# A change to a kernel

A Trainium2 kernel in Tile. Each change is traced through the code before it is run; then its result is given, and at the end why.

## The inputs

From the reference program:

~~~python
D_MODEL = 2048
BATCH = 1
SEQ = 256
DEPTH = 1
MEM_TOKENS = 256
ML_HEADS = 6
ML_DQK = 128
ML_DV = 256
ML_CONV = 4
ML_CHUNK = 64
RET_HEADS = 6
RET_DQK = 128
RET_DV = 256
RET_CHUNK = 64
XA_HEADS = 4
XA_DH = 256
ROPE_BASE = 10000.0
EPS = 1e-6
N_BRANCH = 3
ML_QK = ML_HEADS * ML_DQK
ML_V = ML_HEADS * ML_DV
RET_QK = RET_HEADS * RET_DQK
RET_V = RET_HEADS * RET_DV
XA_W = XA_HEADS * XA_DH
IN_SIZES = (ML_QK, ML_QK, ML_V, ML_V, ML_V, ML_HEADS, ML_HEADS,
            RET_QK, RET_QK, RET_V, RET_V, XA_W, XA_W, N_BRANCH * D_MODEL)
N_IN = sum(IN_SIZES)
kernel_name = "hybrid_mlstm_retention_memxattn_gated"
_drawn_inputs = setup_inputs
def setup_inputs(seed: int = 0) -> dict:
    key = jax.random.key(seed)
    ks = jax.random.split(key, 17)
    f32 = jnp.float32
    def nrm(k, shape, scale):
        return jax.random.normal(k, shape, f32) * scale
    x = nrm(ks[0], (BATCH, SEQ, D_MODEL), 1.0)
    mem = nrm(ks[1], (BATCH, MEM_TOKENS, D_MODEL), 1.0)
    positions = jnp.broadcast_to(jnp.arange(SEQ, dtype=jnp.int32), (BATCH, SEQ))
    ln_g = 1.0 + nrm(ks[2], (DEPTH, D_MODEL), 0.02)
    mem_ln_g = 1.0 + nrm(ks[3], (DEPTH, D_MODEL), 0.02)
    w_in = nrm(ks[4], (DEPTH, D_MODEL, N_IN), D_MODEL ** -0.5)
    f_off = sum(IN_SIZES[:6])
    b_in = nrm(ks[5], (DEPTH, N_IN), 0.01)
    b_in = b_in.at[:, f_off:f_off + ML_HEADS].add(jnp.linspace(3.0, 6.0, ML_HEADS, dtype=f32))
    conv_w = nrm(ks[6], (DEPTH, ML_CONV, 2 * ML_QK), ML_CONV ** -0.5)
    conv_b = nrm(ks[7], (DEPTH, 2 * ML_QK), 0.01)
    ml_hnorm_g = 1.0 + nrm(ks[8], (DEPTH, ML_V), 0.02)
    ret_hnorm_g = 1.0 + nrm(ks[9], (DEPTH, RET_V), 0.02)
    w_mem_kv = nrm(ks[10], (DEPTH, D_MODEL, 2 * XA_W), D_MODEL ** -0.5)
    w_br_ml = nrm(ks[11], (DEPTH, ML_V, D_MODEL), ML_V ** -0.5)
    w_br_ret = nrm(ks[12], (DEPTH, RET_V, D_MODEL), RET_V ** -0.5)
    w_br_xa = nrm(ks[13], (DEPTH, XA_W, D_MODEL), XA_W ** -0.5)
    w_out = nrm(ks[14], (DEPTH, D_MODEL, D_MODEL), D_MODEL ** -0.5)
    final_g = 1.0 + nrm(ks[15], (D_MODEL,), 0.02)
    return {"x": x, "mem": mem, "positions": positions, "ln_g": ln_g, "mem_ln_g": mem_ln_g,
            "w_in": w_in, "b_in": b_in, "conv_w": conv_w, "conv_b": conv_b,
            "ml_hnorm_g": ml_hnorm_g, "ret_hnorm_g": ret_hnorm_g, "w_mem_kv": w_mem_kv,
            "w_br_ml": w_br_ml, "w_br_ret": w_br_ret, "w_br_xa": w_br_xa, "w_out": w_out,
            "final_g": final_g}
def setup_inputs(seed=0):
    import zlib
    import numpy as np
    out = dict(_drawn_inputs(seed))
    spreads = {}
    factors = {'ln_g': 3.907,
     'mem_ln_g': 30.419,
     'conv_b': 64.0,
     'ml_hnorm_g': 200.0,
     'ret_hnorm_g': 135.775,
     'final_g': 20.598}
    for name, (base, spread) in spreads.items():
        noise = np.random.default_rng([zlib.crc32(name.encode()), seed]).standard_normal(out[name].shape)
        drawn = base * np.exp(spread * noise) if base else spread * noise
        out[name] = __import__('jax').numpy.asarray(drawn.astype(out[name].dtype))
    for name, factor in factors.items():
        out[name] = (out[name] * factor).astype(out[name].dtype)
    return out
~~~

## The kernel

This version passes the check below. Parts that the changes do not touch are left out, as marked.

~~~python
import numpy as np
from contextlib import ExitStack
import concourse.bass as bass
import concourse.tile as tile
from concourse import mybir
from concourse._compat import with_exitstack
F32 = mybir.dt.float32
F32R = mybir.dt.float32r
I32 = mybir.dt.int32
AF = mybir.ActivationFunctionType
ALU = mybir.AluOpType
AX = mybir.AxisListType
PSUM = bass.MemoryType.PSUM
P = 128
D = 2048
T = 256
NKT = D // P
NML = 6
NXA = 4
EPS = 1e-6
NEG = -1e30
LA = 3
NSPLIT = 4
NRAW = 3
NWARM = 10
CST_W = NKT + 48 + 12 * 3 + 1 + 64 + P + T
def _cols():
    qk, v = 768, 1536
    o_mlq = 0
    o_mlk = o_mlq + qk
    o_mlv = o_mlk + qk
    o_mlo = o_mlv + v
    o_mlz = o_mlo + v
    o_i = o_mlz + v
    o_f = o_i + 6
    o_rq = o_f + 6
    o_rk = o_rq + qk
    o_rv = o_rk + qk
    o_rz = o_rv + v
    o_xq = o_rz + v
    o_xz = o_xq + 1024
    o_g = o_xz + 1024
    def r(a, n):
        return list(range(a, a + n))
    ch = []
    for p in range(2):
        ch.append(("mk", p, "w_mem_kv", r(512 * p, 512)))
        ch.append(("mv", p, "w_mem_kv", r(1024 + 512 * p, 512)))
    for p in range(2):
        ch.append(("xq", p, "w_in", r(o_xq + 512 * p, 512)))
        ch.append(("xz", p, "w_in", r(o_xz + 512 * p, 512)))
        if p == 0:
            ch.append(("if", 0, "w_in", r(o_f, 6) + r(o_i, 6)))
    for c in range(4):
        ch.append(("g", (2, c), "w_in", r(o_g + 4096 + 512 * c, 512)))
    for c in range(4):
        ch.append(("br", (2, c), "w_br_xa", r(512 * c, 512)))
    for p in range(3):
        ch.append(("mqk", p, "w_in", r(o_mlq + 256 * p, 256) + r(o_mlk + 256 * p, 256)))
        ch.append(("mvv", p, "w_in", r(o_mlv + 512 * p, 512)))
        ch.append(("mo", p, "w_in", r(o_mlo + 512 * p, 512)))
        ch.append(("mz", p, "w_in", r(o_mlz + 512 * p, 512)))
    for c in range(4):
        ch.append(("g", (0, c), "w_in", r(o_g + 512 * c, 512)))
    for c in range(4):
        ch.append(("br", (0, c), "w_br_ml", r(512 * c, 512)))
    for p in range(3):
        ch.append(("rqk", p, "w_in", r(o_rq + 256 * p, 256) + r(o_rk + 256 * p, 256)))
        ch.append(("rvv", p, "w_in", r(o_rv + 512 * p, 512)))
        ch.append(("rz", p, "w_in", r(o_rz + 512 * p, 512)))
    for c in range(4):
        ch.append(("g", (1, c), "w_in", r(o_g + 2048 + 512 * c, 512)))
    for c in range(4):
        ch.append(("br", (1, c), "w_br_ret", r(512 * c, 512)))
    for c in range(3):
        ch.append(("out", c, "w_out", r(512 * c, 512)))
    for c in range(2):
        ch.append(("fin", c, "w_out", r(1536 + 256 * c, 256)))
    return ch
_ROWS = {"w_in": 2048, "w_mem_kv": 2048, "w_br_xa": 1024, "w_br_ml": 1536, "w_br_ret": 1536, "w_out": 2048}
class Job:
    def __init__(self, gen, deps=()):
        self.gen = gen
        self.deps = [d for d in deps if d is not None]
        self.done = False
    def ready(self):
        return all(d.done for d in self.deps)
    def step(self):
        try:
            next(self.gen)
        except StopIteration:
            self.done = True
class Background:
    def __init__(self):
        self.jobs = []
        self.turn = 0
    def add(self, gen, deps=()):
        j = Job(gen, deps)
        self.jobs.append(j)
        return j
    def step(self):
        act = [j for j in self.jobs if j.ready()][:2]
        if not act:
            return
        self.turn += 1
        j = act[self.turn % len(act)]
        j.step()
        if j.done:
            self.jobs.remove(j)
    def finish(self, jobs):
        while any(not j.done for j in jobs):
            self.step()
@with_exitstack
def body(ctx, tc, A, out):
    nc = tc.nc
    V, S, G, PE = nc.vector, nc.scalar, nc.gpsimd, nc.tensor
    sb = ctx.enter_context(tc.tile_pool(name="sb", bufs=1))
    pp = ctx.enter_context(tc.tile_pool(name="pp", bufs=1, space=PSUM))
    ctx.enter_context(tc.manual_schedule())
    names = {}
    def til(tag, shape, dt=F32, bufs=1):
        names[tag] = names.get(tag, 0) + 1
        return sb.tile(shape, dt, tag=tag, name=f"{tag}_{names[tag]}", bufs=bufs)
    def bank(tag="bg", bufs=4):
        names[tag] = names.get(tag, 0) + 1
        return pp.tile([P, 512], F32, tag=tag, name=f"{tag}_{names[tag]}", bufs=bufs)
    def stage(w=512):
        return til("st", [P, 512], bufs=4)[:, :w]
    def f32(ap):
        return ap.bitcast(F32)
    bg = Background()
    chunks = _cols()
    stream = []
    wi = 0
    aux = {6: [("ss", "mem", 0, 0)], 7: [("ss", "mem", 1, 1)], 10: [("xT", "x", 0, 0)], 11: [("xT", "x", 1, 1)],
           15: [("ss", "x", 0, 0)], 17: [("ss", "x", 1, 1)]}
    for ci, (kind, idx, wname, cols) in enumerate(chunks):
        if kind == "if":
            stream.append(("if", ci, 0))
            continue
        for kg in range(_ROWS[wname] * len(cols) // (P * D)):
            stream.append(("w", ci, kg, wi))
            wi += 1
    NS = len(stream)
    raws = {}
    halves = {}
    memG = til("memG", [P, NKT])
    S.dma_start(memG, A["mem_ln_g"])
    memraw = til("aTl", [P, NKT, T])
    ones = til("ones", [P, P])
    G.memset(ones, 1.0)
    nhalf = til("nhalf", [P, 4])
    G.memset(nhalf, -0.5)
    S.copy(til("warm", [P, 1]), ones[:, 0:1])
    wps = bank()
    for _ in range(NWARM):
        PE.matmul(wps[:, :P], lhsT=ones, rhs=ones, start=True, stop=True)
    memTh = til("mgd", [P, NKT, T], F32R)
    memTl = til("oT1", [P, NKT, T], F32R)
    scr = til("gs", [P, 16, 256])
    aux_buf = [til("oT2", [P, D]), scr[:, :8, :].rearrange("p a t -> p (a t)")]
    def dma(si):
        e = stream[si]
        t = til("raw", [P, D], bufs=NRAW)
        raws[si] = t
        if e[0] == "w" and e[3] == 6:
            nc.sync.dma_start(cst, A["cst"])
            nc.sync.dma_start(posi, A["positions"])
        if e[0] == "w" and e[3] == 20:
            bg.add(trig_job())
        if e[0] == "w" and e[3] == 40:
            nc.sync.dma_start(dret, A["dret"])
        if e[0] == "w":
            src = A["w"][e[3]]
            if si == 0:
                for k in range(4):
                    nc.sync.dma_start(memraw[:, k, :], A["memT"][:, k, :])
                    nc.sync.dma_start(t[:, k * 512:(k + 1) * 512], src[:, k * 512:(k + 1) * 512])
            elif si < NRAW:
                for k in range(2):
                    kt = 4 * si + 2 * k
                    nc.sync.dma_start(memraw[:, kt:kt + 2, :], A["memT"][:, kt:kt + 2, :])
                    nc.sync.dma_start(t[:, k * 1024:(k + 1) * 1024], src[:, k * 1024:(k + 1) * 1024])
            else:
                nc.sync.dma_start(t, src)
        elif e[0] == "if":
            nc.sync.dma_start(t, A["w_if"])
        if e[0] == "w":
            for x in aux.get(e[3], ()):
                src = A[x[1]][x[2]] if x[0] == "ss" else A["xT"][:, x[2] * D:(x[2] + 1) * D]
                nc.sync.dma_start(aux_buf[x[3]], src)
    for si in range(NRAW):
        dma(si)
    nc.sync.dma_start(memraw[:, 4 * NRAW:, :], A["memT"][:, 4 * NRAW:, :])
    cst = til("cst", [P, CST_W])
    off = [0]
    def part(w):
        off[0] += w
        return cst[:, off[0] - w:off[0]]
    xG, convw, convb = part(NKT), part(48).rearrange("p (b k) -> p b k", k=4), part(12)
    hg = {"ml_hnorm_g": part(12), "ret_hnorm_g": part(12)}
    bif, freq, ident, mask = part(1), part(64), part(P), part(T)
    posi = til("posi", [P, 2], I32)
    dret = til("dret", [P, NML, T])
    aTh = til("aTh", [P, NKT, T], F32R)
    aTl = til("aTl", [P, NKT, T], F32R)
    ssq = {n: til("ss_" + n, [P, 2]) for n in ("mem", "x")}
    rms = {n: til("r_" + n, [P, 2]) for n in ("mem", "x")}
    def split_act(h, l, src, g):
        S.activation(h, src, AF.Copy, bias=0.0, scale=g)
        V.scalar_tensor_tensor(l, src, g, f32(h), op0=ALU.mult, op1=ALU.subtract)
    def split_one(wh, wl, raw):
        S.copy(wh, raw)
        V.tensor_tensor(wl, raw, f32(wh), op=ALU.subtract)
    units, extra = [], []
    for si, e in enumerate(stream):
        if e[0] == "w":
            for x in aux.get(e[3], ()):
                extra.extend((x, i) for i in range(4 if x[0] == "xT" else 1))
        for hf in range(2):
            units.append((si, hf))
# ... lines 222 to 229 left out
        raw = raws[si]
# ... lines 231 to 250 left out
    def split_aux(e, hf):
        raw = aux_buf[e[3]]
        if e[0] == "ss":
            n, tb = e[1], e[2]
            S.activation(raw, raw, AF.Square, accum_out=ssq[n][:, tb:tb + 1])
            if tb == 1:
                V.tensor_scalar(ssq[n], ssq[n], 1.0 / D, EPS, op0=ALU.mult, op1=ALU.add)
                G.tensor_tensor(rms[n], ssq[n], nhalf[:, :2], op=ALU.pow)
        else:
            for k in range(2 * hf, 2 * hf + 2):
                kt = e[2] * 8 + k
                split_act(aTh[:, kt, :], aTl[:, kt, :], raw[:, k * T:(k + 1) * T], xG[:, kt:kt + 1])
    cosT = til("cosT", [P, 2, 64])
    sinT = til("sinT", [P, 2, 64])
    inv2pi = _inv2pi_parts()
    def trig_job():
        posf = til("posf", [P, 2])
        G.tensor_copy(posf, posi)
        ang, a1, a2, pr, fr, acc, it = (scr[:, 8 + i, :P] for i in range(7))
        a1, it = a1.bitcast(F32R), it.bitcast(I32)
        for tb in range(2):
            G.tensor_scalar(ang[:, tb * 64:(tb + 1) * 64], freq, posf[:, tb:tb + 1], None, op0=ALU.mult)
        yield
        yield
        S.copy(a1, ang)
        yield
        G.tensor_tensor(a2, ang, f32(a1), op=ALU.subtract)
        def wrap(x):
            G.tensor_copy(it, x)
            G.tensor_copy(fr, it)
            G.tensor_tensor(x, x, fr, op=ALU.subtract)
        yield
        first = True
        for c in reversed(inv2pi):
            for a in (a2, a1):
                if first:
                    G.tensor_scalar(acc, f32(a), c, None, op0=ALU.mult)
                    wrap(acc)
                    first = False
                else:
                    G.tensor_scalar(pr, f32(a), c, None, op0=ALU.mult)
                    wrap(pr)
                    G.tensor_tensor(acc, acc, pr, op=ALU.add)
                    wrap(acc)
                yield
                yield
        big = 12582912.0
        for dst, off in ((sinT, 0.0), (cosT, 0.25)):
            if off:
                yield
                G.tensor_scalar(acc, acc, off, None, op0=ALU.add)
            G.tensor_scalar(fr, acc, big, None, op0=ALU.add)
            G.tensor_scalar(fr, fr, big, None, op0=ALU.subtract)
            G.tensor_tensor(pr, acc, fr, op=ALU.subtract)
            G.tensor_scalar(pr, pr, 0.49999997, -0.49999997, op0=ALU.min, op1=ALU.max)
            yield
            yield
            S.activation(dst.rearrange("p a b -> p (a b)"), pr, AF.Sin, bias=0.0, scale=6.2831853)
        yield
    MT = til("MT", [P, T], F32R)
    sel = til("sel", [P, NML], F32R)
    cT = til("cT", [P, 2, P])
    enm = til("enm", [P, 2, NML])
    def gate_rows_job(psif):
        rows = iter([0, 1, 2, 3, 4, 5, 6, 7, 15])
        R = lambda: scr[:, next(rows), :]
        RT = R()
        G.memset(RT, 0.0)
        rb = bank()
        for tb in range(2):
            dg = stage(128)
            V.tensor_scalar(dg, ident, rms["x"][:, tb:tb + 1], None, op0=ALU.mult)
            PE.matmul(rb[:, tb * P:(tb + 1) * P], lhsT=ones, rhs=dg, start=True, stop=True)
        rbs = R()
        S.copy(rbs, rb[:, :T])
        fi = R()[:38]
        S.copy(fi, psif[64:102, :T])
        V.tensor_tensor(fi, fi, psif[:38, :T], op=ALU.add)
        V.tensor_tensor(fi, fi, rbs[:38], op=ALU.mult)
        V.tensor_scalar(fi, fi, bif[:38, 0:1], None, op0=ALU.add)
        yield
        f = fi[:6]
# ... lines 333 to 336 left out
        S.activation(e, e, AF.Exp, bias=0.0, scale=-1.0)
        u = R()[:6]
        V.tensor_scalar(u, e, 1.0, None, op0=ALU.add)
        ln = R()[:6]
        S.activation(ln, u, AF.Ln)
        V.tensor_scalar(u, u, 1.0, None, op0=ALU.subtract)
        V.tensor_tensor(e, e, u, op=ALU.subtract)
        yield
        V.tensor_tensor(ln, ln, e, op=ALU.add)
        lf = u
        V.scalar_tensor_tensor(lf, f, 0.0, ln, op0=ALU.min, op1=ALU.subtract)
        b = R()[:6]
        for tb in range(2):
            sl = slice(tb * P, (tb + 1) * P)
            V.tensor_tensor_scan(b[:, sl], ones[:6], lf[:, sl], 0.0, op0=ALU.mult, op1=ALU.add)
        a = RT[:6]
        V.tensor_tensor(a, ti, b, op=ALU.subtract)
        yield
        zero = R()
        G.memset(zero, 0.0)
        G.tensor_copy(MT, zero)
        V.tensor_tensor(sel, ident[:, 0:6], ident[:, 32:38], op=ALU.add)
        M = zero[:6]
        V.tensor_tensor_scan(M[:, :P], a[:, :P], a[:, :P], 0.0, op0=ALU.max, op1=ALU.max)
        mp = til("mp", [P, 1])[:6]
# ... lines 362 to 367 left out
        yield
        ps = bank()
        for tb in range(2):
            PE.transpose(ps[:, tb * P:(tb + 1) * P], RT[:, tb * P:(tb + 1) * P], ident)
        S.copy(cT.rearrange("p a b -> p (a b)"), ps[:, :T])
        S.activation(enm, cT[:, :, 64:70], AF.Exp)
        yield
    tr = {}
    vals = {}
    gz = {}
    jobs = {}
    outT = {}
    def evac(ps, bias, dst, r):
        V.scalar_tensor_tensor(dst, ps, r, bias, op0=ALU.mult, op1=ALU.add)
    def transposes_job(us, dst, off=0, tbs=(0, 1)):
        yield
        for tb in tbs:
            ps = bank()
            for j in range(4):
                PE.transpose(ps[:, j * P:(j + 1) * P], us[tb][:, j * P:(j + 1) * P], ident)
            S.copy(dst[:, :, off + tb * P:off + (tb + 1) * P], ps.rearrange("p (j t) -> p j t", j=4))
            yield
    def xa_core(h):
        p, hh = divmod(h, 2)
        kT, qT, v, z = tr["k", p], tr["q", p], vals["x", p], gz["x", p]
        ps = bank()
        for tb in range(2):
            for db in range(2):
# ... lines 396 to 400 left out
        V.tensor_scalar(nm, nm, 0.0625, None, op0=ALU.mult)
        pr = til("core", [P, 512], bufs=4)
        for tb in range(2):
# ... lines 404 to 407 left out
        ps = bank()
        for tb in range(2):
# ... lines 410 to 415 left out
        ps = bank()
        o = til("core", [P, 512], bufs=4)
        for tb in range(2):
# ... lines 419 to 422 left out
        for tb in range(2):
# ... lines 424 to 427 left out
    def out_transposes(o, h, g):
        ps = bank()
        for db in range(2):
            for tb in range(2):
                c = (db * 2 + tb) * P
                PE.transpose(ps[:, c:c + P], o[:, tb * T + db * P:tb * T + (db + 1) * P], ident)
        if g is None:
            hv, lv = (out_part(x, 2 * h, 2).rearrange("p a t -> p (a t)") for x in "hl")
            S.copy(hv, ps)
            V.tensor_tensor(lv, ps, f32(hv), op=ALU.subtract)
        else:
            for db in range(2):
                k = 2 * h + db
                split_act(out_part("h", k)[:, 0], out_part("l", k)[:, 0], ps[:, db * T:(db + 1) * T], g[:, k:k + 1])
        yield
    def conv_job(us, p):
        uT = til("q", [P, 4, 260])
        V.memset(uT[:, :, 0:3], 0.0)
        yield from transposes_job(us, uT, off=3)
        y = scr[:, 8:12, :]
        for j in range(4):
            blk = (0 if j < 2 else 6) + 2 * p + j % 2
            V.tensor_scalar(y[:, j, :], uT[:, j, 0:T], convw[:, blk, 0:1], convb[:, blk:blk + 1],
                            op0=ALU.mult, op1=ALU.add)
            for k in range(1, 4):
                V.scalar_tensor_tensor(y[:, j, :], uT[:, j, k:k + T], convw[:, blk, k:k + 1], y[:, j, :],
                                       op0=ALU.mult, op1=ALU.add)
            yield
        qk = til("k", [P, 4, T], bufs=2)
        S.activation(qk, y, AF.Sigmoid)
        yf, qf = y.rearrange("p a t -> p (a t)"), qk.rearrange("p a t -> p (a t)")
        G.tensor_tensor(qf, qf, yf, op=ALU.mult)
        tr["m", p] = qk
        yield
    def head_norm(ps, h, z, hh, den=None):
        st = til("bst", [P, 2, 6], bufs=2)
        mv = til("bmv", [P, 2, 2], bufs=2)
        o = til("core", [P, 512], bufs=4)
        for tb in range(2):
            V.bn_stats(st[:, tb, :], ps[tb])
            V.bn_aggr(mv[:, tb, :], st[:, tb, :])
        rs = til("rs", [P, 2], bufs=2)
        if den is not None:
            V.reciprocal(den, den)
            V.tensor_tensor(rs, mv[:, :, 1], den, op=ALU.mult)
            V.tensor_tensor(rs, rs, den, op=ALU.mult)
            V.tensor_scalar(rs, rs, EPS, None, op0=ALU.add)
        else:
            V.tensor_scalar(rs, mv[:, :, 1], EPS, None, op0=ALU.add)
        G.tensor_tensor(rs, rs, nhalf[:, :2], op=ALU.pow)
        for tb in range(2):
            V.scalar_tensor_tensor(o[:, tb * T:(tb + 1) * T], ps[tb], mv[:, tb, 0:1],
                                   z[:, tb, hh * T:(hh + 1) * T], op0=ALU.subtract, op1=ALU.mult)
        if den is not None:
            G.tensor_tensor(rs, rs, den, op=ALU.mult)
        yield
        for tb in range(2):
            S.activation(o[:, tb * T:(tb + 1) * T], o[:, tb * T:(tb + 1) * T], AF.Copy, bias=0.0,
                         scale=rs[:, tb:tb + 1])
        return o
    def ml_core(h):
        p, hh = divmod(h, 2)
        mb = bank()
        PE.matmul(mb[:, :T], lhsT=sel[:, h:h + 1].to_broadcast([P, P]), rhs=MT, start=True, stop=True)
        dm = til("core", [P, 512], bufs=4)
        V.scalar_tensor_tensor(dm[:, :T], mb[:, :T], -1.0, mask, op0=ALU.mult, op1=ALU.add)
        dd = til("core", [P, 512], bufs=4)
        S.activation(dd[:, P:2 * P], mb[:, P:T], AF.Exp, bias=cT[:, 0, 32 + h:33 + h], scale=-1.0)
        S.activation(dd[:, 0:P], dm[:, :P], AF.Exp, bias=cT[:, 0, h:h + 1])
        S.activation(dd[:, 2 * P:3 * P], dm[:, P:T], AF.Exp, bias=cT[:, 1, h:h + 1])
        yield
        qk, v, z = tr["m", p], vals["m", p], gz["m", p]
        q, k = qk[:, hh, :], qk[:, 2 + hh, :]
        s = bank()
        PE.matmul(s[:, :T], lhsT=k[:, :P], rhs=q, start=True, stop=True)
        PE.matmul(s[:, T:T + P], lhsT=k[:, P:], rhs=q[:, P:], start=True, stop=True)
        V.scalar_tensor_tensor(dd[:, :3 * P], s[:, :3 * P], float(P) ** -0.5, dd[:, :3 * P],
                               op0=ALU.mult, op1=ALU.mult)
        yield
        ps = [bank(), bank()]
        vv = [v[:, tb, hh, :] for tb in range(2)]
        PE.matmul(ps[0][:, :T + 1], lhsT=dd[:, :P], rhs=vv[0], start=True, stop=True)
        PE.matmul(ps[1][:, :T + 1], lhsT=dd[:, P:2 * P], rhs=vv[0], start=True, stop=False)
        PE.matmul(ps[1][:, :T + 1], lhsT=dd[:, 2 * P:3 * P], rhs=vv[1], start=False, stop=True)
        den = til("den", [P, 2], bufs=2)
        for tb in range(2):
            pd = ps[tb][:, T:T + 1]
            V.tensor_tensor(den[:, tb:tb + 1], pd, enm[:, tb, h:h + 1], op=ALU.max)
            V.scalar_tensor_tensor(den[:, tb:tb + 1], pd, -1.0, den[:, tb:tb + 1], op0=ALU.mult, op1=ALU.max)
        o = yield from head_norm([p[:, :T] for p in ps], h, z, hh, den)
        yield
        yield from out_transposes(o, h, hg["ml_hnorm_g"])
    def rope_job(us, p):
        cs = [[t[:, tb, None, :].to_broadcast([P, 8, 64]) for t in (cosT, sinT)] for tb in range(2)]
        rot = []
        for tb in range(2):
            u = us[tb].rearrange("p (g d) -> p g d", d=64)
            a, b = til("core", [P, 512], bufs=4), til("core", [P, 512], bufs=4)
            av, bv = (x.rearrange("p (g d) -> p g d", d=64) for x in (a, b))
            V.tensor_tensor(av, u, cs[tb][0], op=ALU.mult)
            V.tensor_tensor(bv, u, cs[tb][1], op=ALU.mult)
            y = us[tb].rearrange("p (g e d) -> p g e d", e=2, d=64)
            av = a.rearrange("p (g e d) -> p g e d", e=2, d=64)
            bv = b.rearrange("p (g e d) -> p g e d", e=2, d=64)
            V.tensor_tensor(y[:, :, 0, :], av[:, :, 0, :], bv[:, :, 1, :], op=ALU.subtract)
            V.tensor_tensor(y[:, :, 1, :], bv[:, :, 0, :], av[:, :, 1, :], op=ALU.add)
            yield
        qk = til("k", [P, 4, T], bufs=2)
        tr["r", p] = qk
        yield from transposes_job(us, qk)
    def ret_core(h):
        p, hh = divmod(h, 2)
        qk, v, z = tr["r", p], vals["r", p], gz["r", p]
        q, k = qk[:, hh, :], qk[:, 2 + hh, :]
        s = bank()
        PE.matmul(s[:, :T], lhsT=k[:, :P], rhs=q, start=True, stop=True)
        PE.matmul(s[:, T:T + P], lhsT=k[:, P:], rhs=q[:, P:], start=True, stop=True)
        dd = til("core", [P, 512], bufs=4)
        V.tensor_tensor(dd[:, :T], s[:, :T], dret[:, h, :], op=ALU.mult)
        V.tensor_tensor(dd[:, T:T + P], s[:, T:T + P], dret[:, h, :P], op=ALU.mult)
        yield
        ps = bank()
        vv = [v[:, tb, hh * T:(hh + 1) * T] for tb in range(2)]
        PE.matmul(ps[:, :T], lhsT=dd[:, :P], rhs=vv[0], start=True, stop=True)
        PE.matmul(ps[:, T:], lhsT=dd[:, P:2 * P], rhs=vv[0], start=True, stop=False)
        PE.matmul(ps[:, T:], lhsT=dd[:, 2 * P:3 * P], rhs=vv[1], start=False, stop=True)
        o = yield from head_norm([ps[:, :T], ps[:, T:]], h, z, hh)
        yield
        yield from out_transposes(o, h, hg["ret_hnorm_g"])
    gs = {}
    merged = [None]
    bigy = {}
    st_out = til("ssy", [P, 2, 5])
    def silu_into(dst, ps, bias, r, extra=None):
        zu = stage()
        evac(ps, bias, zu, r)
        S.activation(dst, zu, AF.Sigmoid)
        G.tensor_tensor(dst, dst, zu, op=ALU.mult)
        if extra is not None:
            G.tensor_tensor(dst, dst, extra, op=ALU.mult)
    def sigmoid_job(t):
        yield
        S.activation(t, t, AF.Sigmoid)
    def new_outT():
        outT[0], outT[1] = til("oT1", [P, NKT, T], F32R), til("oT2", [P, 8, T], F32R)
    def out_part(x, k, n=1):
        k += 12 * (x == "l")
        return outT[0][:, k:k + n] if k < NKT else outT[1][:, k - NKT:k - NKT + n]
    def merge_job(c, us):
        yield
        ps = [bank(), bank()]
        for j in range(4):
            for tb in range(2):
                PE.transpose(ps[j // 2][:, (j % 2) * T + tb * P:(j % 2) * T + (tb + 1) * P],
                             us[tb][:, j * P:(j + 1) * P], ident)
        for i in range(2):
            h = outT["mh"][:, 4 * c + 2 * i:4 * c + 2 * i + 2, :].rearrange("p a t -> p (a t)")
            l = outT["ml"][:, 4 * c + 2 * i:4 * c + 2 * i + 2, :].rearrange("p a t -> p (a t)")
            S.copy(h, ps[i])
            V.tensor_tensor(l, ps[i], f32(h), op=ALU.subtract)
        yield
    core_jobs = {"x": [], "m": [], "r": []}
    mjobs = []
    def finish(ci, ps, bias, tbs=(0, 1)):
        kind, idx, _, _ = chunks[ci]
        r = rms["x"]
        if kind == "mk":
            us = [stage(), stage()]
            for tb in range(2):
                S.activation(us[tb], ps[tb], AF.Copy, bias=0.0, scale=rms["mem"][:, tb:tb + 1])
            tr["k", idx] = til("k", [P, 4, T], bufs=2)
            jobs["k", idx] = bg.add(transposes_job(us, tr["k", idx]))
        elif kind == "mv":
            vals["x", idx] = til("v", [P, 2, 512], bufs=2)
            for tb in range(2):
                S.activation(vals["x", idx][:, tb, :], ps[tb], AF.Copy, bias=0.0,
                             scale=rms["mem"][:, tb:tb + 1])
        elif kind in ("xq", "mqk", "rqk"):
            us = [stage(), stage()]
            for tb in range(2):
                evac(ps[tb], bias, us[tb], r[:, tb:tb + 1])
            if kind == "xq":
                tr["q", idx] = til("q", [P, 4, 260])[:, :, :T]
                jobs["q", idx] = bg.add(transposes_job(us, tr["q", idx]))
            elif kind == "mqk":
                jobs["m", idx] = bg.add(conv_job(us, idx))
            else:
                jobs["r", idx] = bg.add(rope_job(us, idx))
        elif kind == "mvv":
            v = til("v", [P, 2, 2, T + 1], bufs=2)
            vals["m", idx] = v
            G.memset(v[:, :, :, T:T + 1], 1.0)
            for tb in range(2):
                V.scalar_tensor_tensor(v[:, tb, :, :T], ps[tb].rearrange("p (a d) -> p a d", a=2), r[:, tb:tb + 1],
                                       bias.rearrange("p (a d) -> p a d", a=2), op0=ALU.mult, op1=ALU.add)
        elif kind == "rvv":
            v = til("v", [P, 2, 512], bufs=2)
            vals["r", idx] = v
            for tb in range(2):
                evac(ps[tb], bias, v[:, tb, :], r[:, tb:tb + 1])
        elif kind == "mo":
            t = til("gz", [P, 2, 512], bufs=2)
            gz["o", idx] = t
            for tb in range(2):
                evac(ps[tb], bias, t[:, tb, :], r[:, tb:tb + 1])
                S.activation(t[:, tb, :], t[:, tb, :], AF.Sigmoid)
        elif kind in ("xz", "mz", "rz"):
            n = kind[0]
            if idx == 0:
                new_outT()
            t = til("gz", [P, 2, 512], bufs=2)
            gz[n, idx] = t
            for tb in range(2):
                silu_into(t[:, tb, :], ps[tb], bias, r[:, tb:tb + 1],
                          gz["o", idx][:, tb, :] if n == "m" else None)
            core, deps = {"x": (xa_core, [("k", idx), ("q", idx)]), "m": (ml_core, [("m", idx), ("rows",)]),
                          "r": (ret_core, [("r", idx)])}[n]
            for hh in range(2):
                core_jobs[n].append(bg.add(core(2 * idx + hh), [jobs[d] for d in deps]))
        elif kind == "g":
            b, c = idx
            if b == 2:
                if c == 0:
                    merged[0] = til("mgd", [P, 4, 2, 512])
                t = merged[0][:, c]
            else:
                if c == 0:
                    if b == 0:
                        bg.finish([jobs["m", i] for i in range(3)])
                    gs[b] = til("gs", [P, 4, 2, 512])
                t = gs[b][:, c]
            gs[b, c] = t
            for tb in range(2):
                evac(ps[tb], bias, t[:, tb, :], r[:, tb:tb + 1])
            jobs["g", b, c] = bg.add(sigmoid_job(t))
        elif kind == "br":
            b, c = idx
            bg.finish([jobs["g", b, c]])
            m = merged[0]
            t = gs[b, c]
            for tb in range(2):
                V.tensor_tensor(t[:, tb, :], t[:, tb, :], ps[tb], op=ALU.mult)
            if b != 2:
                for tb in range(2):
                    e = G if b == 0 else V
                    e.tensor_tensor(m[:, c, tb, :], m[:, c, tb, :], t[:, tb, :], op=ALU.add)
            if b == 1:
                mjobs.append(bg.add(merge_job(c, [m[:, c, 0, :], m[:, c, 1, :]])))
        else:
            W = len(chunks[ci][3])
            c0 = chunks[ci][3][0]
            n = idx if kind == "out" else 3 + idx
            x, g = bigy["x"], bigy["g"]
            for tb in tbs:
                y = x[:, tb, c0:c0 + W]
                V.tensor_tensor(y, y, ps[tb][:, :W], op=ALU.add)
                S.activation(stage(W), y, AF.Square, accum_out=st_out[:, tb, n:n + 1])
                if n < 4:
                    G.tensor_tensor(y, y, g[:, c0:c0 + W], op=ALU.mult)
# ... lines 687 to 703 left out
    def load_bias(ci):
        kind = chunks[ci][0]
        if chunks[ci][2] != "w_in" or kind == "if":
            bias_of[ci] = None
            return
        t = til("bias", [P, 512], bufs=2)
        nc.sync.dma_start(t, bass.AP(tensor=A["bias"].tensor, offset=A["bias"].offset + nbias[0] * 512,
                                     ap=[[0, P], [1, 512]]))
        nbias[0] += 1
        bias_of[ci] = t
    def products(i, u):
# ... lines 715 to 717 left out
        kind, idx, wname, cols = chunks[ci]
        wh, wl = halves.pop(u)
        if e[0] == "if":
# ... lines 721 to 723 left out
            for k in range(8):
                kt = hf * 8 + k
                a = wh[:, k * P:(k + 1) * P]
                PE.matmul(ps[:, :T], lhsT=a, rhs=aTh[:, kt, :], start=kt == 0, stop=False)
                PE.matmul(ps[:, :T], lhsT=a, rhs=aTl[:, kt, :], start=False, stop=kt == NKT - 1)
            if hf == 1:
                jobs["rows",] = bg.add(gate_rows_job(ps))
            return
        nk = _ROWS[wname] // P
        W = len(cols)
        nu = 1024 // W
        k0 = (e[2] * 2 + hf) * nu
        if k0 == 0:
            if wname.startswith("w_br"):
                bg.finish(core_jobs[{"w_br_xa": "x", "w_br_ml": "m", "w_br_ret": "r"}[wname]])
            psums[ci] = [bank("d0", 2), bank("d1", 2)]
            if kind == "out" and idx == 0:
                bigy["x"] = til("gs", [P, 2, D])
                bigy["g"] = til("oT2", [P, D])
                for tb in range(2):
                    S.dma_start(bigy["x"][:, tb], A["x"][tb])
                S.dma_start(bigy["g"], bass.AP(tensor=A["final_g"].tensor, offset=A["final_g"].offset, ap=[[0, P], [1, D]]))
            if kind == "br" and idx == (1, 0):
                outT["mh"] = til("aTh", [P, NKT, T], F32R)
                outT["ml"] = til("aTl", [P, NKT, T], F32R)
        if kind == "out" and idx == 0 and k0 % 4 == 0:
            bg.finish([mjobs[k0 // 4]])
        if wname == "w_mem_kv":
            sh, sl = memTh, memTl
        elif wname == "w_in":
            sh, sl = aTh, aTl
        elif wname == "w_out":
            sh, sl = outT["mh"], outT["ml"]
        else:
            sh = sl = None
        def run(kts, tbs):
            for kt, a, b in kts:
                for tb in tbs:
                    ps = psums[ci][tb][:, :W]
                    t = slice(tb * P, (tb + 1) * P)
                    if sh is None:
                        h, l = out_part("h", kt)[:, 0, t], out_part("l", kt)[:, 0, t]
                    else:
                        h, l = sh[:, kt, t], sl[:, kt, t]
                    PE.matmul(ps, lhsT=h, rhs=a, start=kt == 0, stop=False)
                    PE.matmul(ps, lhsT=h, rhs=b, start=False, stop=False)
                    PE.matmul(ps, lhsT=l, rhs=a, start=False, stop=kt == nk - 1)
# ... lines 771 to 817 left out
def _host(inputs):
    a = {k: np.asarray(v) for k, v in inputs.items()}
    d = {}
    mats = {"w_in": a["w_in"][0], "w_mem_kv": a["w_mem_kv"][0], "w_br_xa": a["w_br_xa"][0],
            "w_br_ml": a["w_br_ml"][0], "w_br_ret": a["w_br_ret"][0], "w_out": a["w_out"][0]}
    tiles, bias = [], []
    for kind, idx, wname, cols in _cols():
        w = mats[wname]
        if kind == "if":
            z = np.zeros((D, P), np.float32)
            z[:, 0:6] = w[:, cols[:6]]
            z[:, 32:38] = w[:, cols[6:]]
            d["w_if"] = z.reshape(NKT, P, P).transpose(1, 0, 2).reshape(P, D)
            b = np.zeros((P, 1), np.float32)
            b[0:6, 0] = a["b_in"][0][cols[:6]]
            b[32:38, 0] = a["b_in"][0][cols[6:]]
            d["b_if"] = b
            continue
        n = len(cols)
        t = w[:, cols].reshape(-1, D // n, P, n).transpose(0, 2, 1, 3).reshape(-1, P, D)
        tiles.append(t)
        if wname == "w_in":
            bias.append(a["b_in"][0][cols])
    d["w"] = np.concatenate(tiles, 0)
    d["bias"] = np.stack(bias, 0)
    def cols_first(v):
        return v.reshape(-1, P).T
    for n in ("x", "mem"):
        t = a[n][0]
        d[n] = t.reshape(2, P, D)
        tt = t.T.reshape(NKT, P, T).transpose(1, 0, 2)
        d[n + "T"] = tt.reshape(P, NKT * T) if n == "x" else tt
    d["mem_ln_g"] = cols_first(a["mem_ln_g"][0])
    d["final_g"] = a["final_g"]
    d["positions"] = a["positions"].reshape(2, P).T
    s, t = np.arange(P)[:, None], np.arange(T)[None, :]
    m = np.where(s <= t[:, :P], 0.0, NEG).astype(np.float32)
    lg = np.log(1.0 - 2.0 ** (-5.0 - np.arange(6))).astype(np.float32).astype(np.float64)
    d["dret"] = np.where(s[:, None] <= t[None], np.exp((t - s)[:, None, :] * lg[None, :, None]) * P ** -0.5,
                         0.0).astype(np.float32)
    freq = (10000.0 ** (-np.arange(64) / 64.0)).astype(np.float32)
    d["cst"] = np.concatenate(
        [cols_first(a["ln_g"][0]), a["conv_w"][0].T.reshape(12, P, 4).transpose(1, 0, 2).reshape(P, 48),
         cols_first(a["conv_b"][0]), cols_first(a["ml_hnorm_g"][0]), cols_first(a["ret_hnorm_g"][0]),
         d.pop("b_if"), np.tile(freq, (P, 1)), np.eye(P, dtype=np.float32), m, m], 1)
    return {k: np.ascontiguousarray(v) for k, v in d.items()}
def _build(host):
    import concourse.bacc as bacc
    nc = bacc.Bacc("TRN2", target_bir_lowering=False, num_devices=1)
    A, arrays = {}, {}
    for n, v in host.items():
        arrays[f"in_{n}_dram"] = v
        A[n] = nc.dram_tensor(f"in_{n}_dram", v.shape, mybir.dt.from_np(v.dtype), kind="ExternalInput").ap()
    out = nc.dram_tensor("out_0_dram", (1, T, D), F32, kind="ExternalOutput").ap()
    with tile.TileContext(nc) as tc:
        body(tc, A, out[0])
    return nc, arrays
def kernel(**inputs):
    from concourse.bass_utils import run_bass_kernel_spmd
    nc, arrays = _build(_host(inputs))
    r = run_bass_kernel_spmd(nc, [arrays], core_ids=[0])
    return r.results[0]["out_0_dram"]
~~~

## The check

Each version is built for the chip and then run in the instruction-level simulator with its race detector on. The run must end, and the outputs must be finite and agree with the reference within bounds. A version can fail by a data race, a semaphore race, a deadlock, NaN or inf, wrong values, a read of memory that it has not written, or a refusal by the build. The simulator fills memory that was never written with NaN and refuses most reads of bytes that still belong to an earlier tile. Tile gives a tile its slot at its first write; tiles of one tag take their slots in the order in which the code first writes them, while other ready work may be reordered; a deadlock over slots is found when the kernel is built.

## Change 1, to the kernel above

~~~diff
--- before.py
+++ after.py
@@ -23,7 +23,7 @@
 NSPLIT = 4
 NRAW = 3
 NWARM = 10
-CST_W = NKT + 48 + 12 * 3 + 1 + 64 + P + T
+CST_W = NKT + 48 + 12 * 3 + 1 + 64 + P + P
 def _cols():
     qk, v = 768, 1536
     o_mlq = 0
@@ -43,6 +43,12 @@
     def r(a, n):
         return list(range(a, a + n))
     ch = []
+    def branch(b, wname):
+        for kind, c in (("g", 0), ("g", 1), ("g", 2), ("br", 0), ("g", 3), ("br", 1), ("br", 2), ("br", 3)):
+            if kind == "g":
+                ch.append(("g", (b, c), "w_in", r(o_g + 2048 * b + 512 * c, 512)))
+            else:
+                ch.append(("br", (b, c), wname, r(512 * c, 512)))
     for p in range(2):
         ch.append(("mk", p, "w_mem_kv", r(512 * p, 512)))
         ch.append(("mv", p, "w_mem_kv", r(1024 + 512 * p, 512)))
@@ -51,27 +57,18 @@
         ch.append(("xz", p, "w_in", r(o_xz + 512 * p, 512)))
         if p == 0:
             ch.append(("if", 0, "w_in", r(o_f, 6) + r(o_i, 6)))
-    for c in range(4):
-        ch.append(("g", (2, c), "w_in", r(o_g + 4096 + 512 * c, 512)))
-    for c in range(4):
-        ch.append(("br", (2, c), "w_br_xa", r(512 * c, 512)))
+    branch(2, "w_br_xa")
     for p in range(3):
         ch.append(("mqk", p, "w_in", r(o_mlq + 256 * p, 256) + r(o_mlk + 256 * p, 256)))
         ch.append(("mvv", p, "w_in", r(o_mlv + 512 * p, 512)))
         ch.append(("mo", p, "w_in", r(o_mlo + 512 * p, 512)))
         ch.append(("mz", p, "w_in", r(o_mlz + 512 * p, 512)))
-    for c in range(4):
-        ch.append(("g", (0, c), "w_in", r(o_g + 512 * c, 512)))
-    for c in range(4):
-        ch.append(("br", (0, c), "w_br_ml", r(512 * c, 512)))
+    branch(0, "w_br_ml")
     for p in range(3):
         ch.append(("rqk", p, "w_in", r(o_rq + 256 * p, 256) + r(o_rk + 256 * p, 256)))
         ch.append(("rvv", p, "w_in", r(o_rv + 512 * p, 512)))
         ch.append(("rz", p, "w_in", r(o_rz + 512 * p, 512)))
-    for c in range(4):
-        ch.append(("g", (1, c), "w_in", r(o_g + 2048 + 512 * c, 512)))
-    for c in range(4):
-        ch.append(("br", (1, c), "w_br_ret", r(512 * c, 512)))
+    branch(1, "w_br_ret")
     for c in range(3):
         ch.append(("out", c, "w_out", r(512 * c, 512)))
     for c in range(2):
@@ -129,6 +126,7 @@
     def f32(ap):
         return ap.bitcast(F32)
     bg = Background()
+    jobs = {}
     chunks = _cols()
     stream = []
     wi = 0
@@ -157,7 +155,7 @@
         PE.matmul(wps[:, :P], lhsT=ones, rhs=ones, start=True, stop=True)
     memTh = til("mgd", [P, NKT, T], F32R)
     memTl = til("oT1", [P, NKT, T], F32R)
-    scr = til("gs", [P, 16, 256])
+    scr = til("gs", [P, 12, 256])
     aux_buf = [til("oT2", [P, D]), scr[:, :8, :].rearrange("p a t -> p (a t)")]
     def dma(si):
         e = stream[si]
@@ -167,9 +165,7 @@
             nc.sync.dma_start(cst, A["cst"])
             nc.sync.dma_start(posi, A["positions"])
         if e[0] == "w" and e[3] == 20:
-            bg.add(trig_job())
-        if e[0] == "w" and e[3] == 40:
-            nc.sync.dma_start(dret, A["dret"])
+            jobs["trig",] = bg.add(trig_job())
         if e[0] == "w":
             src = A["w"][e[3]]
             if si == 0:
@@ -199,9 +195,9 @@
         return cst[:, off[0] - w:off[0]]
     xG, convw, convb = part(NKT), part(48).rearrange("p (b k) -> p b k", k=4), part(12)
     hg = {"ml_hnorm_g": part(12), "ret_hnorm_g": part(12)}
-    bif, freq, ident, mask = part(1), part(64), part(P), part(T)
+    bif, freq, ident, mask = part(1), part(64), part(P), part(P)
     posi = til("posi", [P, 2], I32)
-    dret = til("dret", [P, NML, T])
+    dret = [None]
     aTh = til("aTh", [P, NKT, T], F32R)
     aTl = til("aTl", [P, NKT, T], F32R)
     ssq = {n: til("ss_" + n, [P, 2]) for n in ("mem", "x")}
@@ -266,7 +262,8 @@
     def trig_job():
         posf = til("posf", [P, 2])
         G.tensor_copy(posf, posi)
-        ang, a1, a2, pr, fr, acc, it = (scr[:, 8 + i, :P] for i in range(7))
+        ang, a1, a2, pr, fr, acc, it = (
+            scr[:, 8 + i // 2, (i % 2) * P:(i % 2 + 1) * P] for i in range(7))
         a1, it = a1.bitcast(F32R), it.bitcast(I32)
         for tb in range(2):
             G.tensor_scalar(ang[:, tb * 64:(tb + 1) * 64], freq, posf[:, tb:tb + 1], None, op0=ALU.mult)
@@ -312,7 +309,7 @@
     cT = til("cT", [P, 2, P])
     enm = til("enm", [P, 2, NML])
     def gate_rows_job(psif):
-        rows = iter([0, 1, 2, 3, 4, 5, 6, 7, 15])
+        rows = iter(range(8))
         R = lambda: scr[:, next(rows), :]
         RT = R()
         G.memset(RT, 0.0)
@@ -352,7 +349,7 @@
         a = RT[:6]
         V.tensor_tensor(a, ti, b, op=ALU.subtract)
         yield
-        zero = R()
+        zero = rbs
         G.memset(zero, 0.0)
         G.tensor_copy(MT, zero)
         V.tensor_tensor(sel, ident[:, 0:6], ident[:, 32:38], op=ALU.add)
@@ -375,7 +372,6 @@
     tr = {}
     vals = {}
     gz = {}
-    jobs = {}
     outT = {}
     def evac(ps, bias, dst, r):
         V.scalar_tensor_tensor(dst, ps, r, bias, op0=ALU.mult, op1=ALU.add)
@@ -485,12 +481,26 @@
             S.activation(o[:, tb * T:(tb + 1) * T], o[:, tb * T:(tb + 1) * T], AF.Copy, bias=0.0,
                          scale=rs[:, tb:tb + 1])
         return o
+    def split_weights(w):
+        h, l = til("ph", [P, 3 * P], F32R, bufs=2), til("pl", [P, 3 * P], F32R, bufs=2)
+        split_one(h, l, w[:, :3 * P])
+        return h, l
+    def weighted_values(ps, pw, v, hh):
+        vh, vl = v
+        n = vh.shape[-1]
+        for tb, blocks in ((0, [(0, 0)]), (1, [(1, 0), (2, 1)])):
+            for i, (c, s) in enumerate(blocks):
+                h, l = (x[:, c * P:(c + 1) * P] for x in pw)
+                PE.matmul(ps[tb][:, :n], lhsT=h, rhs=vh[:, s, hh, :], start=i == 0, stop=False)
+                PE.matmul(ps[tb][:, :T], lhsT=h, rhs=vl[:, s, hh, :], start=False, stop=False)
+                PE.matmul(ps[tb][:, :n], lhsT=l, rhs=vh[:, s, hh, :], start=False, stop=i == len(blocks) - 1)
     def ml_core(h):
         p, hh = divmod(h, 2)
         mb = bank()
         PE.matmul(mb[:, :T], lhsT=sel[:, h:h + 1].to_broadcast([P, P]), rhs=MT, start=True, stop=True)
         dm = til("core", [P, 512], bufs=4)
-        V.scalar_tensor_tensor(dm[:, :T], mb[:, :T], -1.0, mask, op0=ALU.mult, op1=ALU.add)
+        V.scalar_tensor_tensor(dm[:, :T].rearrange("p (a t) -> p a t", a=2), mb[:, :T].rearrange("p (a t) -> p a t", a=2),
+                               -1.0, mask[:, None, :].to_broadcast([P, 2, P]), op0=ALU.mult, op1=ALU.add)
         dd = til("core", [P, 512], bufs=4)
         S.activation(dd[:, P:2 * P], mb[:, P:T], AF.Exp, bias=cT[:, 0, 32 + h:33 + h], scale=-1.0)
         S.activation(dd[:, 0:P], dm[:, :P], AF.Exp, bias=cT[:, 0, h:h + 1])
@@ -503,12 +513,10 @@
         PE.matmul(s[:, T:T + P], lhsT=k[:, P:], rhs=q[:, P:], start=True, stop=True)
         V.scalar_tensor_tensor(dd[:, :3 * P], s[:, :3 * P], float(P) ** -0.5, dd[:, :3 * P],
                                op0=ALU.mult, op1=ALU.mult)
+        pw = split_weights(dd)
         yield
         ps = [bank(), bank()]
-        vv = [v[:, tb, hh, :] for tb in range(2)]
-        PE.matmul(ps[0][:, :T + 1], lhsT=dd[:, :P], rhs=vv[0], start=True, stop=True)
-        PE.matmul(ps[1][:, :T + 1], lhsT=dd[:, P:2 * P], rhs=vv[0], start=True, stop=False)
-        PE.matmul(ps[1][:, :T + 1], lhsT=dd[:, 2 * P:3 * P], rhs=vv[1], start=False, stop=True)
+        weighted_values(ps, pw, v, hh)
         den = til("den", [P, 2], bufs=2)
         for tb in range(2):
             pd = ps[tb][:, T:T + 1]
@@ -543,15 +551,13 @@
         PE.matmul(s[:, :T], lhsT=k[:, :P], rhs=q, start=True, stop=True)
         PE.matmul(s[:, T:T + P], lhsT=k[:, P:], rhs=q[:, P:], start=True, stop=True)
         dd = til("core", [P, 512], bufs=4)
-        V.tensor_tensor(dd[:, :T], s[:, :T], dret[:, h, :], op=ALU.mult)
-        V.tensor_tensor(dd[:, T:T + P], s[:, T:T + P], dret[:, h, :P], op=ALU.mult)
-        yield
-        ps = bank()
-        vv = [v[:, tb, hh * T:(hh + 1) * T] for tb in range(2)]
-        PE.matmul(ps[:, :T], lhsT=dd[:, :P], rhs=vv[0], start=True, stop=True)
-        PE.matmul(ps[:, T:], lhsT=dd[:, P:2 * P], rhs=vv[0], start=True, stop=False)
-        PE.matmul(ps[:, T:], lhsT=dd[:, 2 * P:3 * P], rhs=vv[1], start=False, stop=True)
-        o = yield from head_norm([ps[:, :T], ps[:, T:]], h, z, hh)
+        V.tensor_tensor(dd[:, :T], s[:, :T], dret[0][:, h, :], op=ALU.mult)
+        V.tensor_tensor(dd[:, T:T + P], s[:, T:T + P], dret[0][:, h, :P], op=ALU.mult)
+        pw = split_weights(dd)
+        yield
+        ps = [bank(), bank()]
+        weighted_values(ps, pw, v, hh)
+        o = yield from head_norm([p[:, :T] for p in ps], h, z, hh)
         yield
         yield from out_transposes(o, h, hg["ret_hnorm_g"])
     gs = {}
@@ -573,8 +579,9 @@
     def out_part(x, k, n=1):
         k += 12 * (x == "l")
         return outT[0][:, k:k + n] if k < NKT else outT[1][:, k - NKT:k - NKT + n]
-    def merge_job(c, us):
-        yield
+    def merge_job(c):
+        yield
+        us = [merged[0][:, c, tb, :] for tb in range(2)]
         ps = [bank(), bank()]
         for j in range(4):
             for tb in range(2):
@@ -610,21 +617,21 @@
                 tr["q", idx] = til("q", [P, 4, 260])[:, :, :T]
                 jobs["q", idx] = bg.add(transposes_job(us, tr["q", idx]))
             elif kind == "mqk":
-                jobs["m", idx] = bg.add(conv_job(us, idx))
+                jobs["m", idx] = bg.add(conv_job(us, idx), [jobs["trig",]])
             else:
                 jobs["r", idx] = bg.add(rope_job(us, idx))
-        elif kind == "mvv":
-            v = til("v", [P, 2, 2, T + 1], bufs=2)
-            vals["m", idx] = v
-            G.memset(v[:, :, :, T:T + 1], 1.0)
-            for tb in range(2):
-                V.scalar_tensor_tensor(v[:, tb, :, :T], ps[tb].rearrange("p (a d) -> p a d", a=2), r[:, tb:tb + 1],
-                                       bias.rearrange("p (a d) -> p a d", a=2), op0=ALU.mult, op1=ALU.add)
-        elif kind == "rvv":
-            v = til("v", [P, 2, 512], bufs=2)
-            vals["r", idx] = v
-            for tb in range(2):
-                evac(ps[tb], bias, v[:, tb, :], r[:, tb:tb + 1])
+        elif kind in ("mvv", "rvv"):
+            n = kind[0]
+            bg.finish(core_jobs[n])
+            w = T + 2 if n == "m" else T
+            vh, vl = til("v", [P, 2, 2, w], F32R, bufs=2), til("vl", [P, 2, 2, T], F32R)
+            vals[n, idx] = vh, vl
+            if n == "m":
+                G.tensor_copy(vh[:, :, :, T:], ones[:, :8].rearrange("p (a b c) -> p a b c", a=2, b=2))
+            for tb in range(2):
+                u = stage()
+                evac(ps[tb], bias, u, r[:, tb:tb + 1])
+                split_one(vh[:, tb, :, :T], vl[:, tb], u.rearrange("p (a d) -> p a d", a=2))
         elif kind == "mo":
             t = til("gz", [P, 2, 512], bufs=2)
             gz["o", idx] = t
@@ -654,8 +661,10 @@
                 if c == 0:
                     if b == 0:
                         bg.finish([jobs["m", i] for i in range(3)])
-                    gs[b] = til("gs", [P, 4, 2, 512])
-                t = gs[b][:, c]
+                        dret[0] = til("q", [P, NML, T])
+                        nc.sync.dma_start(dret[0], A["dret"])
+                    gs[b] = til("gs", [P, 3, 2, 512])
+                t = gs[b][:, c % 3]
             gs[b, c] = t
             for tb in range(2):
                 evac(ps[tb], bias, t[:, tb, :], r[:, tb:tb + 1])
@@ -671,8 +680,8 @@
                 for tb in range(2):
                     e = G if b == 0 else V
                     e.tensor_tensor(m[:, c, tb, :], m[:, c, tb, :], t[:, tb, :], op=ALU.add)
-            if b == 1:
-                mjobs.append(bg.add(merge_job(c, [m[:, c, 0, :], m[:, c, 1, :]])))
+            if b == 1 and c:
+                mjobs.append(bg.add(merge_job(c)))
         else:
             W = len(chunks[ci][3])
             c0 = chunks[ci][3][0]
@@ -737,15 +746,17 @@
             if wname.startswith("w_br"):
                 bg.finish(core_jobs[{"w_br_xa": "x", "w_br_ml": "m", "w_br_ret": "r"}[wname]])
             psums[ci] = [bank("d0", 2), bank("d1", 2)]
-            if kind == "out" and idx == 0:
-                bigy["x"] = til("gs", [P, 2, D])
-                bigy["g"] = til("oT2", [P, D])
-                for tb in range(2):
-                    S.dma_start(bigy["x"][:, tb], A["x"][tb])
-                S.dma_start(bigy["g"], bass.AP(tensor=A["final_g"].tensor, offset=A["final_g"].offset, ap=[[0, P], [1, D]]))
-            if kind == "br" and idx == (1, 0):
+            if kind == "br" and idx == (1, 1):
                 outT["mh"] = til("aTh", [P, NKT, T], F32R)
                 outT["ml"] = til("aTl", [P, NKT, T], F32R)
+                mjobs.append(bg.add(merge_job(0)))
+        if kind == "out" and idx == 0 and k0 == 8:
+            bigy["x"] = til("oT1", [P, 2, D])
+            bigy["g"] = til("oT2", [P, D])
+            for tb in range(2):
+                nc.sync.dma_start(bigy["x"][:, tb], A["x"][tb])
+            nc.sync.dma_start(bigy["g"], bass.AP(tensor=A["final_g"].tensor, offset=A["final_g"].offset,
+                                                 ap=[[0, P], [1, D]]))
         if kind == "out" and idx == 0 and k0 % 4 == 0:
             bg.finish([mjobs[k0 // 4]])
         if wname == "w_mem_kv":
@@ -859,7 +870,7 @@
     d["cst"] = np.concatenate(
         [cols_first(a["ln_g"][0]), a["conv_w"][0].T.reshape(12, P, 4).transpose(1, 0, 2).reshape(P, 48),
          cols_first(a["conv_b"][0]), cols_first(a["ml_hnorm_g"][0]), cols_first(a["ret_hnorm_g"][0]),
-         d.pop("b_if"), np.tile(freq, (P, 1)), np.eye(P, dtype=np.float32), m, m], 1)
+         d.pop("b_if"), np.tile(freq, (P, 1)), np.eye(P, dtype=np.float32), m], 1)
     return {k: np.ascontiguousarray(v) for k, v in d.items()}
 def _build(host):
     import concourse.bacc as bacc
~~~

### Trace

1. Hunks in order.
- `CST_W` loses 128 columns. `_cols` gets `branch`, order g0 g1 g2 br0 g3 br1 br2 br3.
- `jobs` moves up. `scr` (tag `gs`) shrinks from 16 to 12 rows.
- `trig_job` is stored in `jobs["trig",]`. The early `dret` DMA goes, and `mask` becomes [P,P].
- `trig_job` packs seven halves into rows 8 to 11. `gate_rows_job` uses rows 0 to 7 and `zero = rbs`.
- `split_weights` (tags `ph`, `pl`) and `weighted_values` are new. Both cores use them, and `ret_core` takes two banks.
- `merge_job` reads `merged` itself. `conv_job` depends on trig.
- `mvv`/`rvv` produce `vh`, `vl` in F32R through `stage()`. `dret` moves to tag `q`.
- `gs[b]` has three slots. `mh`/`ml` and merge 0 move to br (1,1). `bigy` moves to `oT1`/`oT2` at `k0 == 8`, on the sync queue.
- The host drops one `m`.

2. Constants: the parts are 16+48+12+12+12+1+64+128+128 = 421. `CST_W` is 16+48+36+1+64+128+128 = 421, and the host concatenates the same widths. The old mask was `m, m`, so the broadcast `mask[:, None, :]` over a=2 gives the same values for both blocks.

3. Chunk order: do weights, bias and columns still match? `_host` iterates `_cols()` for both `tiles` and `bias`, and the device iterates the same list. `o_g + 2048 * b` gives 4096, 0 and 2048 for b = 2, 0, 1, as before. The `aux` indices reach only wi 17. mk/mv take wi 0 to 15, xq0 16 to 19 and xz0 20 to 23, all before the first branch, so they do not move.

4. `scr`, 12 rows: trig rows are 8+i//2 for i=0..6, so 8,8,9,9,10,10,11, in distinct halves. `aux_buf[1]` is rows 0 to 7 and is disjoint. Conv writes `scr[:, 8:12, :]`. Could it run between trig's steps? `bg.add(conv_job(us, idx), [jobs["trig",]])` makes it unready until trig is done. The key exists, since `dma` of wi 20 comes long before mqk 0. This closes.

5. Gate rows: the old list had nine entries with `zero` last, on row 15. The eight earlier calls fit `range(8)`. `rbs` is last read, as printed, by `V.tensor_tensor(fi, fi, rbs[:38], ...)`, several yields before `G.memset(zero, 0.0)`. Both touch the same tile, so the dependency tracking orders them. The memset covers all 128 partitions, so `G.tensor_copy(MT, zero)` reads written bytes. A few gate lines are left out; nothing printed reads `rbs` again.

6. `gs` as next owner: scr is 12*256 = 3072 elements and `[P, 3, 2, 512]` is 3072. Can a job still use scr when `gs[0]` is first written? Conv jobs are finished there, and they required trig. The gate job is done too: mvv 1 runs `bg.finish(core_jobs["m"])`, whose cores depend on `("rows",)`. This is tighter than before.

7. Three slots in a branch: g0→0, g1→1, g2→2, and br0 consumes slot 0 with `t[:, tb, :] * ps` and the add into `m`. Then g3→0 (3 % 3). br0 first finishes its sigmoid job, and the finish of chunk br0 precedes that of g3, so the evac over slot 0 follows the multiply and add in traced order and is made to wait for them. br3 uses `gs[b, 3]`, slot 0 again. For b = 2 the tile is `merged` with four slots, so nothing rotates.

8. `dret` in tag `q`: 1536 elements against 1040, so the slot grows. The last earlier users are conv's `uT` (three tiles), and the three conv jobs are finished just above. ml_core reads `tr["m"]` in tag `k`, not `q`. The DMA waits only for reads already issued, so weights queued behind it on sync cannot be what it waits for. `dret[0]` is set at g (0,0), before any ret_core.

9. Values: `G.tensor_copy(vh[:, :, :, T:], ones[:, :8]...)` is [P,2,2,2] on both sides, T to 258. GpSimd writing SBUF F32R already occurs with `MT`. The split writes columns 0 to T of both `tb`. `vl` has one buffer: is `vl` of p still read when p+1 is written? `bg.finish(core_jobs[n])` issues all cores of smaller p first. rvv 0 finds an empty list, but br (0,0) had finished the m cores. The finish terminates, because each core's dependency is already in the job list.

10. Matmuls: for tb 0, block 0 with source 0; for tb 1, block 1 with source 0 and block 2 with source 1. These match the removed `dd[:, P:2P]` with vv[0] and `dd[:, 2P:3P]` with vv[1]. The first matmul of each bank is `start=True` over n = 258 columns, 1032 bytes, inside 2 KiB. The narrower vl matmul accumulates on columns already written. The last one stops at n. Column T sums h and l against 1.0, giving the denominator; vl needs no such column because 1.0 has no remainder. The Trainium skill (PSUM page) says a later `first_mm` in one bank and quadrant clears another group's bits; here each group has its own bank, so that does not arise. The dropped l*l term is the same one the projections drop.

11. Banks: 4 `bg` + 2 `d0` + 2 `d1` = 8. ret_core's two banks are written and read by `head_norm` before its yield. `s` is read before its yield. No core holds a bank across a step, so four suffice.

12. Stage slots (4): mqk takes 1,2, mvv 3,4, mz 1,2. Does mz's write wait for transposes not yet issued? Formerly reuse came at the next mqk. Conv's reads of `us` are issued by its third step; mvv, mo and mz supply 24 units between. In the ret phase: rqk1 3,4, rvv1 1,2, rz1 3,4. rvv1 finishes the two earlier cores, so rope 1 rises to the first two active jobs with 8 units of rz1 left for about five steps. How often `bg.step` is called lies in left-out lines. Trig is also old by then, since br (2,0) forces many steps. The margin looks ample, though its rate is not printed.

13. `core`, `ph`, `pl`: with two cores alternating, each takes one ph/pl pair and reads it in its next step, so two buffers suffice. `dd` is now last read even earlier, at the split. ret cores: dd A, dd B, o C, o D; rope then takes A,B and C,D. The second core's transposes of `o` are issued by then, as the alternation leaves it at most a step behind.

14. `mh`/`ml` at br (1,1): the last reader of aTh/aTl is g (1,3), whose products precede it. merge 0 needs br (1,0)'s add, and that finish lies a whole chunk earlier. br (1,1..3) append merges 1 to 3, so `mjobs[k0 // 4]` keeps its indices.

15. `bigy`: for `out`, k0 = 0,2,4,6,8, so 8 is hit once, before finish of out 0. oT1 is 4096 elements and oT2 2048. Their last readers, br (1,3) products, are already issued, so the sync DMAs cannot wait on later weights.

16. Space: -512 (cst) -6144 (dret) -4096 (gs) +1984 (q) +0 (v, padded) +4096 (vl) +6144 (ph, pl) = +1472 bytes. The buffers in `split` are left out, so no total can be formed; the growth is small.

17. Weighing: no printed line gives a certain fault. The riskiest new access is g (b,3)'s evac over slot 0 of `gs[b]`, closed by br0's finish preceding g3's. The residual risks are the stage rotation against the unprinted step rate and about 1.4 KiB of SBUF. The forecast is a pass.

Verdict before the run: it passes the check (chance of passing: 79 in 100).

### Result

The version passed the check.

## Why change 1 passed

A near version deadlocked:

~~~text
DeadlockException: Deadlock detected!
Tile raw_190_8115 (needed by I-8116, InstDMACopy from kernel.py::181) is waiting for a slot of tag 'raw' of pool 'sb' (bufs=3); all of that tag's slots are held by raw_187_7993, raw_188_8027, raw_189_8061.
Tile aTh_2_7956 (needed by I-8107, InstTensorCopy from kernel.py::592) is waiting for a slot of tag 'aTh' of pool 'sb' (bufs=1); all of that tag's slots are held by aTh_1_109.
If the tiles on a line above must be live at the same time, raise bufs= for their tag or give some of them another tag.
  line 886, in kernel: nc, arrays = _build(_host(inputs))
  line 881, in _build: with tile.TileContext(nc) as tc:
~~~

From that version to this one:

~~~diff
--- before.py
+++ after.py
@@ -580,6 +580,7 @@
         k += 12 * (x == "l")
         return outT[0][:, k:k + n] if k < NKT else outT[1][:, k - NKT:k - NKT + n]
-    def merge_job(c, us):
-        yield
+    def merge_job(c):
+        yield
+        us = [merged[0][:, c, tb, :] for tb in range(2)]
         ps = [bank(), bank()]
         for j in range(4):
@@ -680,6 +681,6 @@
                     e = G if b == 0 else V
                     e.tensor_tensor(m[:, c, tb, :], m[:, c, tb, :], t[:, tb, :], op=ALU.add)
-            if b == 1:
-                mjobs.append(bg.add(merge_job(c, [m[:, c, 0, :], m[:, c, 1, :]])))
+            if b == 1 and c:
+                mjobs.append(bg.add(merge_job(c)))
         else:
             W = len(chunks[ci][3])
@@ -746,7 +747,8 @@
                 bg.finish(core_jobs[{"w_br_xa": "x", "w_br_ml": "m", "w_br_ret": "r"}[wname]])
             psums[ci] = [bank("d0", 2), bank("d1", 2)]
-            if kind == "br" and idx == (1, 0):
+            if kind == "br" and idx == (1, 1):
                 outT["mh"] = til("aTh", [P, NKT, T], F32R)
                 outT["ml"] = til("aTl", [P, NKT, T], F32R)
+                mjobs.append(bg.add(merge_job(0)))
         if kind == "out" and idx == 0 and k0 == 8:
             bigy["x"] = til("oT1", [P, 2, D])
~~~

The easiest place to break is the reuse of tags `aTh` and `aTl` (one buffer each) by `outT["mh"]` and `outT["ml"]`. In the order of `branch`, g (1,3) follows br (1,0), and its products still read the old tiles through `sh, sl = aTh, aTl`.

The near version queued merge 0 when br (1,0) finished, so a background step could issue its first write during g (1,3). Its message fits: `aTh_2_7956` waits for the only slot, held by `aTh_1_109`, while `raw_190_8115` finds all three `raw` slots held. I-8107 is likely `S.copy(h, ps[i])`. The splits that free `raw` tiles likely queue behind it on ScalarE, and the remaining g (1,3) products need those splits, so `aTh_1_109` is never released. The message does not print that middle link.

This version uses `if b == 1 and c:` for later merges and queues merge 0 under `idx == (1, 1)`. By then the products of g (1,3), the last `w_in` chunk, are already issued, so the copy waits only on earlier work.

The deciding rule comes from the code order and the message: the first write of a one-buffer tag must not precede, in an in-order stream, work that the old tile's last readers need.

On a chip. No chip run of this version is shown, and a pass in the simulator leaves that open.

The trace in hindsight. The forecast was right. Step 14 decided it: "the last reader of aTh/aTl is g (1,3), whose products precede it". Step 17 ranks the `gs` slot as riskiest, though the near version's run points to step 14's place.

Recounted and standing: 421 columns, 3072 elements for `gs`, 1032 bytes per first matmul in `ml_core`, 24 units, +1472 bytes. Step 10 gives 258 columns for each bank's first matmul, which is false for `ret_core`: there `w` is `T`, so the width is 256 columns, 1024 bytes, and its conclusion stands.

Step 5's "eight earlier calls" rests on left-out lines, since six calls before `zero` are printed. Step 11's claim on cores rests partly on `xa_core`'s left-out lines. Step 12 rests on the unprinted step rate. The pass settles for the build and simulator that the rows suffice, no slot deadlock over banks or stages arises, and SBUF space is enough.

To carry over. When chunks are reordered and a one-buffer tag is reused by a background job, find the last chunk that reads the old tile. Check that the job issues its first write only after those reads are issued, since an earlier write can block the engine that feeds them.
